# A change to a kernel

A Trainium2 kernel in raw Bass. Each change is traced through the code before it is run; then its result is given, and at the end why.

## The inputs

From the reference program:

~~~python
D_MODEL = 1024
BATCH = 1
SEQ = 256
DEPTH = 2
BLOCK = 128
A_WIDTH = D_MODEL // 2
A_HEAD_DIM = 64
A_HEADS = A_WIDTH // A_HEAD_DIM
A_KV_HEADS = A_HEADS // 4
WINDOW = 128
B_WIDTH = D_MODEL - A_WIDTH
SSM_GROUP = 16
SSM_GROUPS = B_WIDTH // SSM_GROUP
SSM_STATE = 64
DT_MIN = 0.001
DT_MAX = 0.1
C_WIDTH = D_MODEL
C_HEADS = A_HEADS
C_HEAD_DIM = C_WIDTH // C_HEADS
C_KV_HEADS = C_HEADS // 4
IDX_HEADS = 8
IDX_DIM = 64
TOPK_MAX = 256
NUM_BUCKETS = 32
REL_MAX_DIST = 1024
EPS = 1e-6
NEG_INF = -1e30
EVEN_SPLITS = (A_WIDTH, A_KV_HEADS * A_HEAD_DIM, A_KV_HEADS * A_HEAD_DIM, A_WIDTH, B_WIDTH, B_WIDTH)
ODD_SPLITS = (C_WIDTH, C_KV_HEADS * C_HEAD_DIM, C_KV_HEADS * C_HEAD_DIM, C_WIDTH,
              IDX_HEADS * IDX_DIM, IDX_DIM, IDX_HEADS)
N_EVEN = (DEPTH + 1) // 2
N_ODD = DEPTH // 2
GRID_W = 64
CTX_LEN = 256
N_MIXERS = 2
N_ATTN_LAYERS = (DEPTH + 1) // 2
N_SSM_LAYERS = DEPTH // 2
HEAD_DIM = 64
N_HEADS = D_MODEL // HEAD_DIM
N_KV_HEADS = N_HEADS // 4
def setup_inputs(seed=0):
    out = dict(first_inputs(seed))
    for name, value in second_inputs(seed + 1).items():
        if name != "x":
            out[name + "_2"] = value
    return out
def setup_inputs(seed=0):
    import zlib
    import numpy as np
    out = dict(_drawn_inputs(seed))
    spreads = {}
    factors = {'norm_g': 2.772,
     'ev_q_norm_g': 8.0,
     'ev_k_norm_g': 8.0,
     'ev_sinks': 4.818,
     'ev_ssm_log_dt': 3.976,
     'ev_ssm_a_re': 200.0,
     'ev_ssm_a_im': 4.087,
     'ev_ssm_b_re': 5.222,
     'ev_ssm_b_im': 5.128,
     'ev_ssm_c_re': 5.246,
     'ev_ssm_c_im': 5.494,
     'ev_glu_b': 8.0,
     'od_q_norm_g': 8.0,
     'od_k_norm_g': 8.0,
     'ada_b_2': 3.453,
     'norm_mix_g_2': 2.819,
     'norm_ffn_g_2': 2.704,
     'attn_sinks_2': 64.0,
     'ssm_conv_b_2': 64.0,
     'ssm_D_2': 120.782,
     'ssm_norm_g_2': 23.52}
    for name, (base, spread) in spreads.items():
        noise = np.random.default_rng([zlib.crc32(name.encode()), seed]).standard_normal(out[name].shape)
        drawn = base * np.exp(spread * noise) if base else spread * noise
        out[name] = __import__('jax').numpy.asarray(drawn.astype(out[name].dtype))
    for name, factor in factors.items():
        out[name] = (out[name] * factor).astype(out[name].dtype)
    return out
~~~

## The kernel

This version passes the check below. Parts that the changes do not touch are left out, as marked.

~~~python
import math
from contextlib import ExitStack
import numpy as np
import concourse.bass as bass
from concourse import mybir
F32 = mybir.dt.float32
BF16 = mybir.dt.bfloat16
F32R = mybir.dt.float32r
ACT = mybir.ActivationFunctionType
ALU = mybir.AluOpType
AX_X = mybir.AxisListType.X
P = 128
D = 1024
KT = D // P
L = 256
# ... lines 16 to 26 left out
FT = FF // P
FH = FT // 2
DI = 2048
DT_ = DI // P
GROUPS = 8
M_HEADS = 32
RING = 4
# ... lines 34 to 38 left out
PI2_B = round((TWO_PI - PI2_A) * 2 ** 20) / 2 ** 20
# ... lines 40 to 54 stand in the diff
    ("od_in", 24), ("qkv", 12), ("w_o", 8),
    ("ffn0a_in", 2 * FH), ("ffn0a_out", KT), ("ffn0b_in", 2 * FH), ("ffn0b_out", KT), ("ssm_dt", 1), ("ssm_in", 48),
    ("ffn1a_in", 2 * FH), ("ffn1a_out", KT), ("ffn1b_in", 2 * FH), ("ffn1b_out", KT),
]
LIN_TILES = [
# ... lines 60 to 73 left out
def bases(table):
    at, out = 0, {}
    for name, n in table:
        out[name] = at
        at += n
    return out
# ... lines 80 to 93 left out
    def link(self, ins):
        self.mark(ins)
        self.settle()
class Memory:
    def __init__(self, tensor, at=0):
        self.tensor, self.at = tensor, at
# ... lines 100 to 124 left out
def twice(ap):
    return ap.unsqueeze(1).to_broadcast([ap.shape[0], 2, ap.shape[1]])
def each(ap, n):
    return ap.unsqueeze(2).to_broadcast([ap.shape[0], ap.shape[1], n])
def program(nc, t):
    with ExitStack() as ctx:
        def sb(name, shape, dt=F32):
            return ctx.enter_context(nc.sbuf_tensor(name, shape, dt))
        sems = {}
        def sig(name):
# ... lines 135 to 141 stand in the diff
        ring = sb("ring", [P, RING, SLOT])
# ... lines 143 to 148 left out
        mod = sb("mod", [P, 2, 48, 2])
        modb = sb("modb", [P, 2, 48])
# ... lines 151 to 156 left out
        def places(*tensors):
            with ExitStack() as shared:
                return [shared.enter_context(nc.sbuf_tensor(n, s, dt)) for n, s, dt in tensors]
        arena, hn = places(("arena", [P, ARENA], F32), ("hn", [P, KT, 2 * L], F32))
        W_UNITS = 4
        hid_split, w_split, hn_hi, _, hn_lo = places(
# ... lines 163 to 165 left out
        _, od_hi, w_split_od = places(
            ("od_start", [P, 20480], F32), ("od_hi", [P, KT, L], F32R), ("w_split_od", [P, W_UNITS, 2, KT * P], F32R))
        od_lo = hn_lo[:, :, L:2 * L]
        _, rows_split, ident_split = places(
            ("rows_start", [P, 27648], F32), ("rows_split", [P, 2, L], F32R), ("ident_split", [P, 2 * M_HEADS], F32R))
        _, w_split_ssm = places(("ssm_start", [P, 18432], F32), ("w_split_ssm", [P, 2, 2, KT * P], F32R))
        whole_arena = sb("whole_arena", [P, ARENA + HN])
        lin = ctx.enter_context(nc.psum_tensor("lin", [P, RING, 2 * L], F32))
        aux = ctx.enter_context(nc.psum_tensor("aux", [P, AUX, 2 * L], F32))
        modp = ctx.enter_context(nc.psum_tensor("modp", [P, 2 * L], F32))
# ... lines 176 to 186 left out
        at = sq0_at = mem.at
        sq0 = mem.take(5, L)
        sq_end = mem.at
        mem.at = at
# ... lines 191 to 194 left out
        mem.at = max(end, sq_end)
# ... lines 196 to 206 left out
        mem.at = sq0_at + 5 * L
        c_tmp = [mem.take(SSM_TILES, STEPS, 16)]
        mem.at = sq0_at + 3 * EV_HEADS * P
# ... lines 210 to 253 left out
        at = mem.at
        sq1 = mem.take(10, L)
        end = mem.at
        mem.at = at
        pt1 = mem.take(OD_HEADS, 3 * P)
        mem.at = max(end, mem.at)
# ... lines 260 to 273 left out
        mem.at = 22528 + HN
# ... lines 275 to 280 left out
        at = mem.at
        xc = mem.take(DT_, L)
        mem.at = at
        state = mem.take(GROUPS, 2, L)
        bm = mem.take(GROUPS, 2 * L)
        cm = mem.take(GROUPS, L)
        x_tok = mem.take(QT, DI)
        at = mem.at
        xc_tok = mem.take(QT, DI)
        end = mem.at
        mem.at = at
        decay = [mem.take(2, 3 * L)]
        from_start = [mem.take(2, 2, L)]
        decay.append(mem.take(2, 3 * L))
        mem.at = end
# ... lines 296 to 319 left out
        def lin_count(tile):
            return tile + 1
        def full(eng, banks, tile, later=0):
            eng.wait_ge(sig(banks + "_full"), later + (lin_count(tile) if banks == "lin" else tile + 1))
# ... lines 324 to 326 left out
        def taken(eng, banks, tile, turns=0):
            sems_, n = (lin_free, RING) if banks == "lin" else (aux_free, AUX)
            eng.wait_ge(sems_[tile % n], turns + (tile // n + 1))
# ... lines 330 to 335 left out
        def cb_tile(g):
# ... lines 337 to 355 stand in the diff
        def by_power(ap, n):
# ... lines 357 to 361 left out
        def turn_u(act, own, quarters):
# ... lines 363 to 369 left out
            act.sem_inc(sig("u_turned"), 1)
        block = ctx.enter_context(nc.Block())
        @block.sync
# ... lines 373 to 380 stand in the diff
                        b, i = b + i * RING, 0
                    if b >= RING or not isinstance(i, int):
                        which, value = used[b - RING] if isinstance(i, int) else used[b]
# ... lines 384 to 390 stand in the diff
                    if b == RING + 1 and name == "ev_in":
                        sp.dma_start(kmat, t["kd"]).then_inc(sig("kd_in"), 16)
                    if b == RING + 2 and name == "ev_in":
                        for dst, const in ((pair[:], "pair"), (qk_g[:], "qk_g"), (sink[:], "sink"), (sc_c[:], "cc"),
                                           (glu_b[:], "glu_b"), (group_pick[:], "group_pick"), (modb[:], "modb"),
# ... lines 396 to 419 left out
        def chain(name):
            if name[:3] == "ssm":
                return "ssm_dt", w_split_ssm, 2, 0
            if name[:4] == "ffn1":
                return "ffn1a_in", w_split, W_UNITS, 0
            if name == "od_in":
# ... lines 426 to 435 stand in the diff
        def weights_hi(act, name, u):
            parts, w, b = unit(name, u)
            act.wait_ge(w_in[b % RING], 16 * (b // RING + 1))
            before = lin_of[name] + u - chain(name)[2]
            if before >= lin_of[chain(name)[0]]:
                full(act, "lin", before)
            act.activation(parts[:, 0], w, ACT.Copy).then_inc(sig("w_high"), 1)
        def weights_lo(dve, name, u):
            parts, w, _ = unit(name, u)
            dve.wait_ge(sig("w_high"), unit_of[name] + u + 1)
            dve.tensor_tensor(parts[:, 1], w, parts[:, 0].bitcast(F32), ALU.subtract).then_inc(sig("w_low"), 1)
        @block.gpsimd
        def _(pool):
# ... lines 449 to 476 left out
            taken(pool, "lin", lin_of["ffn0b_out"] + KT - 1)
            for dst, name in ((conv_w, "conv_w"), (tri, "tri")):
                pool.dma_start(dst, t[name]).then_inc(sig("ssm_in"), 16)
            def gate_y(n):
# ... lines 481 to 490 stand in the diff
                gate_y(n)
# ... lines 492 to 494 left out
        def ada_copies(act, first, n):
            for m in range(first, first + n):
                act.wait_ge(sig("ada_used"), 4 * m + 4)
# ... lines 498 to 504 stand in the diff
                if before is not None:
                    before(kt)
                if after is not None:
                    taken(act, "lin", lin_of[after] + kt)
                act.activation(hn[:, kt, 0:width], xres[:, kt, 0:width], ACT.Square).then_inc(sig("squares"), 1)
            if meanwhile is not None:
                meanwhile()
            tile = aux_of[f"norm{k}"]
            full(act, "aux", tile)
# ... lines 514 to 519 stand in the diff
                    act.wait_ge(sig("scaled"), KT * nth + kt + 1)
                    for s in range(width // L):
                        cols = hn[:, kt, s * L:(s + 1) * L]
                        by = mod[:, layer, chunk * KT + kt, s:s + 1]
                        if split:
                            act.activation(hn_hi[:, kt, s * L:(s + 1) * L], cols, ACT.Identity, bias=by)
                        ins = act.activation(cols, cols, ACT.Identity, bias=by)
                    ins.then_inc(sig("shifted" if split else "hn_ready"), 1)
# ... lines 528 to 540 left out
            full(act, "aux", tile)
            frees(act.activation(head_roots[:, 0:n], aux[:, tile % AUX, 0:n], ACT.Sqrt, scale=scale, bias=eps[:]),
                  "aux", tile)
# ... lines 544 to 549 left out
                full(dve, "aux", tile)
# ... lines 551 to 554 left out
                    frees(ins, "aux", tile)
# ... lines 556 to 558 left out
                full(act, "aux", tile)
                frees(act.activation(dst(m), src(aux[:, tile % AUX]), ACT.Copy), "aux", tile)
# ... lines 561 to 578 left out
        def second_block_scalar(act, own):
            full(act, "aux", aux_of["out1"] + 7)
# ... lines 581 to 587 stand in the diff
                if n + W_UNITS < 12:
                    weights_hi(act, "qkv", n + W_UNITS)
# ... lines 590 to 593 left out
            for i in range(AT_HEADS + 2):
# ... lines 595 to 603 left out
                            frees(ins, "aux", tile)
# ... lines 605 to 612 left out
                if 8 <= i < 11:
                    weights_hi(act, "w_o", i - 8)
            full(act, "lin", output_tile(7))
# ... lines 616 to 622 stand in the diff
                weights_hi(act, "ssm_dt", 0)
                weights_hi(act, "ssm_in", 0)
            act_norm(act, 4, 2 * L, "ffn0b_out", (1, 0, 2), True, first_weights)
            weights_hi(act, "ssm_in", 1)
            weights_hi(act, "ssm_in", 2)
            act.wait_ge(sig("dt_abs"), 1)
            own.link(act.activation(dt_tmp, dt_tmp, ACT.Exp, scale=-1.0))
# ... lines 630 to 632 left out
                tile = lin_of["ssm_in"] + n
# ... lines 634 to 651 left out
                full(act, "aux", tile)
                frees(act.activation(state[:, g].rearrange("p a b -> p (a b)"), aux[:, tile % AUX, :], ACT.Copy),
                      "aux", tile)
# ... lines 655 to 658 left out
            for h in range(M_HEADS):
                between, since = decay[h // 2 % 3][:, h % 2], from_start[h // 2 % 3][:, h % 2]
# ... lines 661 to 664 left out
                for d, qt, lo_, hi_, at in (parts[0], parts[3]):
                    own.mark(act.activation(between[:, at:at + L], aux[:, tile % AUX, d * L:(d + 1) * L], ACT.Relu,
                                            bias=cols_g[:, 0, qt, d * 32 + h:d * 32 + h + 1]))
                own.settle()
# ... lines 669 to 683 stand in the diff
        def turned_copies(eng, name, n, dst, per_row, parity, copy):
            for q in range(parity, n, 2):
                tile = aux_of[name] + q
                full(eng, "aux", tile)
                out, src = dst[:, q // per_row, (q % per_row) * 2 * L:(q % per_row + 1) * 2 * L], aux[:, tile % AUX, :]
                frees(copy(out, src, ACT.Copy) if parity == 0 else copy(out, src), "aux", tile)
        def normed(dve, k, width, a, shifted=False, split=None):
            def low(kt):
                dve.wait_ge(sig("shifted"), KT * split + kt + 1)
# ... lines 693 to 695 left out
            taken(dve, "aux", tile)
            dve.reciprocal(rcol[:, 0:width // P], rcol[:, 0:width // P]).then_inc(sig("rms"), 1)
            full(dve, "aux", tile + 1)
            for kt in range(KT):
                for s in range(width // L):
                    cols = slice(s * L, (s + 1) * L)
# ... lines 702 to 710 left out
            frees(dve.tensor_copy(rcol[:, 0:1], rcol[:, 0:1]), "aux", tile + 1)
# ... lines 712 to 734 left out
                full(dve, "aux", tile)
# ... lines 736 to 743 left out
                    in1=add, op0=ALU.mult, op1=ALU.add), "aux", tile)
                if n in (1, 5):
                    for m in range(2 if n == 1 else 3):
                        taken(dve, "aux", tile - m)
                    maxima(dve, own, layer, n // 4, logits, stats, sinks)
        def gated_tile(dve, tile, n, layer, chunk, parts):
            full(dve, "lin", tile)
            for s in range(parts):
                cols = slice(s * L, (s + 1) * L)
# ... lines 753 to 761 left out
        def modulated(dve, own, k, width, layer, chunk, split=None):
# ... lines 763 to 784 left out
        def convolve(dve, own, n):
            tile = lin_of["ssm_in"] + n
# ... lines 787 to 796 left out
            own.link(dve.scalar_tensor_tensor(out=dst[:, :, 1:L], in0=src[:, :, 0:L - 1], scalar=w(0),
# ... lines 798 to 808 stand in the diff
                weights_lo(dve, "qkv", u)
# ... lines 810 to 819 left out
                full(dve, "aux", tile)
                frees(tt(rope_tmp, aux[:, tile % AUX].rearrange("p (a b) -> p a b", a=2), twice(rope_cs[:, 1, :]),
                         ALU.mult), "aux", tile)
                own.link(tt(part, part, twice(rope_cs[:, 0, :]), ALU.mult))
                taken(dve, "aux", tile)
                own.link(tt(part, part, rope_tmp, ALU.add))
            dve.sem_inc(sig("roped"), 1)
# ... lines 827 to 830 left out
                        full(dve, "aux", tile)
# ... lines 832 to 857 left out
            weights_lo(dve, "w_o", 3)
            for n in range(KT):
                weights_lo(dve, *(("w_o", n + W_UNITS) if n < W_UNITS else ("ffn0a_in", n - W_UNITS)))
                gated_tile(dve, lin_of["w_o"] + n, n, 0, 2, 2)
# ... lines 862 to 867 stand in the diff
            modulated(dve, own, 4, 2 * L, 1, 0, 2)
            weights_lo(dve, "ssm_in", 1)
            tile = lin_of["ssm_dt"]
# ... lines 871 to 886 left out
            dve.wait_ge(sig("ssm_in"), 32)
# ... lines 888 to 931 left out
            for i in range(DT_ + 3):
# ... lines 933 to 935 left out
                    full(dve, "aux", tile)
# ... lines 937 to 945 left out
                    frees(tt(c[:, 2, P:L], products[:, 3 * P:4 * P], tri[:, 1], ALU.mult), "aux", tile)
                for h in range(2 * i, 2 * i + 2) if i < DT_ else ():
                    tile = bc_tile(h)
                    full(dve, "aux", tile)
# ... lines 950 to 955 left out
                for h in range(2 * i - 2, 2 * i) if 1 <= i <= DT_ else ():
                    taken(dve, "aux", cb_tile(h // 4))
                    dve.wait_ge(sig("decays"), h + 1)
                    for d, qt, lo_, hi_, at in parts:
                        m = decay[(i - 1) % 3][:, h % 2, at:at + hi_ - lo_]
# ... lines 961 to 966 stand in the diff
            inverses(dve, "y_norm", 2 * GROUPS)
            for n in range(DT_):
                tile = aux_of["over_y_norm"] + n // 4
                full(dve, "aux", tile)
                ins = stt(out=ys[:, n], in0=ys[:, n], scalar=ssm_cols[:, 1, n:n + 1],
# ... lines 972 to 981 stand in the diff
        def _(act):
# ... lines 983 to 1009 left out
                    tile = lin_of["ev_in"] + n
# ... lines 1011 to 1037 left out
            for h in range(2):
                tile = aux_of["s5_y"] + h
                full(act, "aux", tile)
# ... lines 1041 to 1046 left out
                late = u_parts[:, 2 * h:2 * h + 2, :, 2:4]
# ... lines 1048 to 1061 stand in the diff
                act.wait_ge(sig("hn_ready"), KT + kt + 1)
                act.activation(od_hi[:, kt, :], hn[:, kt, 0:L], ACT.Copy).then_inc(sig("od_high"), 1)
            for m in range(2, W_UNITS):
                weights_hi(act, "od_in", m)
            into = [ki] + [qi[:, n] for n in range(4)] + [k1[:, n] for n in range(2)] + \
                [v1[:, n] for n in range(2)] + [q1[:, n] for n in range(8)] + [gate1[:, n] for n in range(8)]
            for n, dst in enumerate(into):
                tile = lin_of["od_ki"] + n
# ... lines 1070 to 1078 left out
                if n >= 6 and n % 2 == 0 and (n - 6) // 2 < 6:
                    m = (n - 6) // 2
                    tile = aux_of["index"] + m
                    full(act, "aux", tile)
# ... lines 1083 to 1101 stand in the diff
            own = Count(dve, sig("dve_own"))
# ... lines 1103 to 1163 left out
            for n in range(2):
                rows, cols = group_rows(n)
# ... lines 1166 to 1174 left out
            dve.sem_inc(sig("b_ready"), 1)
# ... lines 1176 to 1189 left out
            dve.sem_inc(sig("c_ready"), 1)
# ... lines 1191 to 1232 left out
            for h in range(2):
# ... lines 1234 to 1245 left out
                dve.sem_inc(sig("s5_x"), 1)
# ... lines 1247 to 1251 left out
                full(dve, "aux", tile)
# ... lines 1253 to 1259 left out
                full(dve, "aux", tile)
                frees(tt(cat[:, n, :], aux[:, tile % AUX, 0:L], gate_a[:, n, :], ALU.mult), "aux", tile)
            for n in range(4):
                tile = lin_of["glu"] + 2 * n
# ... lines 1264 to 1278 left out
            full(dve, "aux", tile)
            frees(ts(wi, aux[:, tile % AUX, 0:16].rearrange("p (a b) -> p a b", a=2), OD_HEADS ** -0.5, None,
                     ALU.mult), "aux", tile)
            taken(dve, "aux", tile)
# ... lines 1283 to 1312 left out
            for n in range(8):
# ... lines 1314 to 1319 stand in the diff
        def _(pe):
# ... lines 1321 to 1325 left out
                pe.wait_ge(sems_[tile % n], tile // n)
# ... lines 1327 to 1333 stand in the diff
                    pe.wait_ge(w_in[b % RING], (i + (b // RING + 1)) * 16)
                    for j in range(tiles):
                        tile = tile0 + k * tiles + j
                        bank = tile % RING
                        if not isinstance(i, int) or tile + i * RING * tiles >= RING:
                            pe.wait_ge(lin_free[bank], i * tiles + tile // RING)
                        for kt in range(kts):
                            at = (j * kts + kt) * m
                            if norm is not None and isinstance(i, int) and i == k == j == 0:
                                pe.wait_ge(sig("hn_ready"), KT * norm + kt + 1)
# ... lines 1344 to 1349 left out
            def split_unit(name, u, kts, x, width, m=P, waits=None):
                parts, _, _ = unit(name, u)
                tile = lin_of[name] + u
                begin("lin", tile)
                pe.wait_ge(sig("w_low"), unit_of[name] + u + 1)
                for kt in range(kts):
                    if waits is not None:
# ... lines 1357 to 1367 left out
            def ada_groups(n):
                pe.wait_ge(sig("ada_copied"), n + 1)
                for j in range(2):
                    at = L + 16 * n + 8 * j
                    ins = mm(modp[:, at:at + 8], ada_sb[:, j * P:(j + 1) * P], group_pick[:], start=True, stop=True)
# ... lines 1373 to 1384 stand in the diff
                        for q in range(4):
                            at = (4 * part + q) * L
                            ins = mm(modp[32 * q:32 * q + 32, 0:L], sc_c[:, kt, :], ring[:, b % RING, at:at + L],
                                     start=kt == 0, stop=kt == KT - 1)
                    ins.then_inc(sig("ada_used"), 1)
                ada_at[0] += blocks
            def head_sums(name, groups, parts, src, squares=None):
                tile = aux_of[name]
                begin("aux", tile)
# ... lines 1394 to 1408 left out
                        begin("aux", tile)
# ... lines 1410 to 1419 left out
            def norm(k, width, between=None):
                tile = aux_of[f"norm{k}"]
                begin("aux", tile)
                pe.wait_ge(sig("square_sums"), k + 1)
                for n in range(width // P):
                    ins = mm(aux[:, tile % AUX, n:n + 1], hn[:, 0, n * P:(n + 1) * P], ones[:, 0:1], start=True, stop=True)
                fills(ins, "aux")
                if between is not None:
                    between()
                begin("aux", tile + 1)
                pe.wait_ge(sig("rms"), k + 1)
                for n in range(width // P):
                    ins = mm(aux[:, (tile + 1) % AUX, n * P:(n + 1) * P], rcol[:, n:n + 1].to_broadcast([P, P]),
                             ident[:], start=True, stop=True)
                fills(ins, "aux")
# ... lines 1435 to 1439 left out
            def ev_in(first, end):
# ... lines 1441 to 1444 left out
                        tile = lin_of["ev_in"] + 2 * n + j
# ... lines 1446 to 1457 left out
                begin("aux", tile)
# ... lines 1459 to 1471 left out
                    begin("aux", tile)
# ... lines 1473 to 1480 left out
                begin("aux", tile)
# ... lines 1482 to 1496 left out
                begin("aux", tile)
# ... lines 1498 to 1508 left out
                begin("aux", tile)
# ... lines 1510 to 1522 left out
                    begin("aux", tile)
# ... lines 1524 to 1533 left out
                    begin("aux", tile)
# ... lines 1535 to 1547 left out
            for j in range(4):
                tile = aux_of["out0"] + j
                begin("aux", tile)
                for s in range(2):
                    h = j + 4 * s
                    taken(pe, "aux", aux_of["probs0"] + h)
                    rows = slice(64 * s, 64 * s + 64)
                    mm(aux[rows, tile % AUX, 0:L], v_tok[:, 0, rows], pt[:, h, 0:L], start=True, stop=False)
# ... lines 1556 to 1569 stand in the diff
                begin("aux", tile)
                taken(pe, "lin", lin_of["od_ki"])
# ... lines 1572 to 1575 left out
            def index(n):
                if not 2 <= n < 8:
                    return
                m = n - 2
                tile = aux_of["index"] + m
                begin("aux", tile)
                if m == 0:
                    taken(pe, "lin", lin_of["od_in"] + 3)
                qt, heads, width = index_heads(m)
                for q, h in enumerate(heads):
                    ins = mm(aux[:, tile % AUX, q * width:(q + 1) * width],
                             half(qi[:, h // 2, qt * P:(qt + 1) * P], h % 2), half(ki, h % 2)[:, 0:width],
                             start=True, stop=True)
                fills(ins, "aux")
            def between(n):
# ... lines 1591 to 1616 stand in the diff
                taken(pe, "aux", aux_of["probs1"] + h)
                cols = slice((h // 4) * P, (h // 4 + 1) * P)
                mm(aux[:, tile % AUX, 0:L], v_tok1[:, 0, cols], pt1[:, h, 0:L], start=True, stop=False)
                ins = mm(aux[:, tile % AUX, P:L], v_tok1[:, 1, cols], pt1[:, h, L:3 * P], start=False, stop=True)
                fills(ins, "aux")
            for n in range(AUX):
# ... lines 1623 to 1629 stand in the diff
                taken(pe, "lin", lin_of["qkv"] + 11 - n)
            for n in range(5):
                tile = aux_of["rope"] + n
                begin("aux", tile)
                part = (k2 if n == 0 else q2[:, 2 * n - 2:2 * n])[:, :, 0:L]
                fills(mm(aux[:, tile % AUX, :], rope_perm, part, start=True, stop=True), "aux")
            for n in range(2):
                tile = aux_of["v_tok2"] + n
                begin("aux", tile)
# ... lines 1639 to 1644 left out
            for i in range(AT_HEADS + 3):
# ... lines 1646 to 1650 left out
                        begin("aux", tile)
                        mm(aux[:, tile % AUX, :], q[:, qt * P:(qt + 1) * P], k, start=True, stop=False)
                        cut = slice((1 - qt) * P, (2 - qt) * P)
                        fills(mm(aux[:, tile % AUX, cut], ident_b, mask_b2[:, qt, :], start=False, stop=True), "aux")
                    tile = score_tile(i, 2)
                    begin("aux", tile)
# ... lines 1657 to 1660 left out
                if i >= 4 and i % 2 == 0:
# ... lines 1662 to 1667 left out
                    for tokens_, kts in ((slice(0, L), range(4)), (slice(L, 2 * L), range(4, 6))):
                        for kt in kts:
                            for s in range(2):
                                rows = slice(64 * s, 64 * s + 64)
                                cols = slice((n // 4) * P + 64 * s, (n // 4) * P + 64 * s + 64)
# ... lines 1673 to 1689 left out
            for n in range(8):
# ... lines 1691 to 1697 stand in the diff
                    split_linear(f"ffn{n}{'ab'[half_]}_out", FH, lambda kt: (hid_split[:, 0, kt, 0:width],
# ... lines 1699 to 1704 stand in the diff
            for tile in range(48):
                width = 2 * L if tile < 24 else L
                split_unit("ssm_in", tile, KT, lambda kt: (hn_hi[:, kt, 0:width], hn_lo[:, kt, 0:width]), width)
            pe.wait_ge(sig("dt_rows"), 1)
            tile = aux_of["ssm_rows"]
            begin("aux", tile)
# ... lines 1711 to 1719 left out
                    begin("aux", tile)
# ... lines 1721 to 1732 left out
                begin("aux", tile)
# ... lines 1734 to 1739 left out
            turn("x_tok", 8, 4, lambda n: ys[:, n, :])
# ... lines 1741 to 1746 stand in the diff
                        tile = cb_tile(g)
                        begin("aux", tile)
# ... lines 1749 to 1754 left out
                        begin("aux", tile)
# ... lines 1756 to 1761 left out
                if i >= 2:
# ... lines 1763 to 1766 left out
                    pe.wait_ge(sig("c_decayed"), 2 * n + 2)
# ... lines 1768 to 1791 left out
def layout(i):
# ... lines 1793 to 1797 left out
    o["ev_in"] = host_tiles(np.concatenate([u, k, v, q[:, pair_q], ga[:, pair_q], gb], axis=1), 2)
    w = i["ev_w_out"][0]
    o["ev_out"] = host_tiles(np.concatenate([w[:512][pair_q], w[512:]]), 2)
    w = i["ev_glu_w"][0]
    o["glu"] = host_tiles(np.concatenate([w[:, s * 512 + n * P:s * 512 + (n + 1) * P] for n in range(4) for s in range(2)],
                                         axis=1), 4)
    w = i["od_w_in"][0]
    q, k, v, g, qi, ki, wi = np.split(w, np.cumsum([1024, 256, 256, 1024, 512, 64]), axis=1)
    small = np.concatenate([ki, wi], axis=1).reshape(KT, P, SMALL)
    o["od_small"] = small.transpose(1, 0, 2).reshape(1, P, KT * SMALL)
    o["od_in"] = host_tiles(np.concatenate([qi, k, v, q, g], axis=1), 2)
# ... lines 1809 to 1816 stand in the diff
    o["cc"] = np.concatenate([cc, np.zeros((P, KT, 30), np.float32)], axis=2)
    o["group_pick"] = (np.arange(P)[:, None] == (32 * np.arange(4)[:, None] + np.arange(2)).reshape(1, 8)).astype(np.float32)
    twice_ = lambda g: np.concatenate([g, g])
    o["qk_g"] = np.stack([twice_(i["ev_q_norm_g"][0]), twice_(i["ev_k_norm_g"][0]), i["od_q_norm_g"][0],
# ... lines 1821 to 1838 left out
    o["qkv"] = host_tiles(np.concatenate([k, v, q[:, slots]], axis=1), 2)
    o["w_o"] = host_tiles(i["attn_w_o_2"][0][slots], 2)
# ... lines 1841 to 1845 left out
        for half, at in (("a", 0), ("b", FH)):
            o[f"ffn{n}{half}_in"] = into[at:at + FH]
            o[f"ffn{n}{half}_out"] = host_tiles(i["ffn_w_down_2"][n][at * P:(at + FH) * P], 1)
    z, xs, bm, cm, dt = np.split(i["ssm_w_in_2"][0], np.cumsum([DI, DI, 1024, 1024]), axis=1)
    o["ssm_in"] = host_tiles(np.concatenate([bm, xs, cm, z], axis=1), 2)
    o["ssm_dt"] = dt.reshape(KT, P, 64).transpose(1, 0, 2).reshape(1, P, KT * 64)
    o["ssm_out"] = host_tiles(i["ssm_w_out_2"][0], 1)
    taps = np.concatenate([i["ssm_conv_w_2"][0], i["ssm_conv_b_2"]])
    xs, bm, cm = np.split(taps, [DI, DI + 1024], axis=1)
# ... lines 1855 to 1892 left out
~~~

## The check

Each version is built for the chip and then run in the instruction-level simulator with its race detector on. The run must end, and the outputs must be finite and agree with the reference within bounds. A version can fail by a data race, a semaphore race, a deadlock, NaN or inf, wrong values, a read of memory that it has not written, or a refusal by the build. The simulator fills memory that was never written with NaN and refuses most reads of bytes that still belong to an earlier tile.

## Change 1, to the kernel above

~~~diff
--- before.py
+++ after.py
@@ -40,15 +40,17 @@
 PI2_C = TWO_PI - PI2_A - PI2_B
 SMALL = 64 + OD_HEADS
 STREAM = [
-    ("ev_in", 9, 2 * KT * P), ("ada0", 8, 2 * KT * P), ("glu", 2, 4 * 4 * P), ("ev_out", 4, 2 * KT * P),
-    ("ada1", 8, 2 * KT * P), ("od_small", 1, KT * SMALL), ("od_in", 24, 2 * KT * P), ("ada2", 20, 2 * KT * P),
-    ("od_out", 4, 2 * KT * P), ("qkv", 6, 2 * KT * P), ("w_o", 4, 2 * KT * P),
-    ("ffn0a_in", FH, 2 * KT * P), ("ffn0a_out", KT, FH * P), ("ffn0b_in", FH, 2 * KT * P), ("ffn0b_out", KT, FH * P),
-    ("ssm_dt", 1, KT * 2 * M_HEADS), ("ssm_in", 24, 2 * KT * P), ("ssm_out", KT, DT_ * P),
-    ("ffn1a_in", FH, 2 * KT * P), ("ffn1a_out", KT, FH * P), ("ffn1b_in", FH, 2 * KT * P), ("ffn1b_out", KT, FH * P),
+    ("ev_in", 9, 2 * KT * P), ("glu", 2, 4 * 4 * P), ("ev_out", 4, 2 * KT * P), ("ada", 4, 2 * KT * P),
+    ("od_small", 1, KT * SMALL), ("od_in", 12, 2 * KT * P), ("ada", 20, 2 * KT * P), ("od_out", 4, 2 * KT * P),
+    ("qkv", 2, 2 * KT * P), ("ada", 4, 2 * KT * P), ("qkv", 4, 2 * KT * P), ("w_o", 4, 2 * KT * P),
+    ("ffn0a_in", 2, 2 * KT * P), ("ada", 4, 2 * KT * P), ("ffn0a_in", FH - 2, 2 * KT * P),
+    ("ffn0a_out", KT, FH * P), ("ffn0b_in", FH, 2 * KT * P), ("ffn0b_out", KT, FH * P),
+    ("ssm_dt", 1, KT * 2 * M_HEADS), ("ssm_in", 1, 2 * KT * P), ("ada", 2, 2 * KT * P), ("ssm_in", 23, 2 * KT * P),
+    ("ada", 10, 2 * KT * P), ("ssm_out", KT, DT_ * P),
+    ("ffn1a_in", 2, 2 * KT * P), ("ada", 4, 2 * KT * P), ("ffn1a_in", FH - 2, 2 * KT * P),
+    ("ffn1a_out", KT, FH * P), ("ffn1b_in", FH, 2 * KT * P), ("ffn1b_out", KT, FH * P),
 ]
 SLOT = 2 * KT * P
-ADA_AT = {"ada0": 0, "ada1": 8, "od_in": 16, "ada2": 28}
 STEPS = 4
 CHUNKS = L // STEPS
 SPLIT = [
@@ -135,7 +137,11 @@
             if name not in sems:
                 sems[name] = ctx.enter_context(nc.semaphore(name))
             return sems[name]
-        block_of = bases([(n, c) for n, c, _ in STREAM])
+        blocks_of, b = {}, 0
+        for name, n, _ in STREAM:
+            blocks_of.setdefault(name, []).extend(range(b, b + n))
+            b += n
+        block_of = {name: blocks[0] for name, blocks in blocks_of.items()}
         lin_of = bases(LIN_TILES)
         aux_of = bases(AUX_TILES)
         unit_of = bases(SPLIT)
@@ -337,19 +343,20 @@
             return aux_of["ssm_heads"] + 5 * g
         def bc_tile(h):
             return aux_of["ssm_heads"] + 5 * (h // 4) + 1 + h % 4
-        used = []
+        used, seen = [], {}
         for name, n, _ in STREAM:
-            if name == "od_in":
-                used += [("ada_used", ADA_AT[name] + m // 2 + 1) if m % 2 else ("w_low", unit_of[name] + m + 2)
-                         for m in range(n)]
-            elif name in unit_of:
-                used += [("w_low", unit_of[name] + dict(SPLIT)[name] // n * (m + 1)) for m in range(n)]
-            elif name[:3] == "ada":
-                used += [("ada_used", ADA_AT[name] + m + 1) for m in range(n)]
-            else:
-                stage = {"od_small": "od_ki"}.get(name, name)
-                tiles = dict(LIN_TILES)[stage] // n
-                used += [("lin_full", lin_count(lin_of[stage] + tiles * (m + 1) - 1)) for m in range(n)]
+            first = seen.get(name, 0)
+            seen[name] = first + n
+            count = len(blocks_of[name])
+            for m in range(first, first + n):
+                if name in unit_of:
+                    used.append(("w_low", unit_of[name] + dict(SPLIT)[name] // count * (m + 1)))
+                elif name == "ada":
+                    used.append(("ada_used", m + 1))
+                else:
+                    stage = {"od_small": "od_ki"}.get(name, name)
+                    tiles = dict(LIN_TILES)[stage] // count
+                    used.append(("lin_full", lin_count(lin_of[stage] + tiles * (m + 1) - 1)))
         def index_heads(m):
             return (1, (m % 2 + 4 * (m // 2), m % 2 + 4 * (m // 2) + 2), L) if m < 4 else \
                 (0, range(m - 4, OD_HEADS, 2), P)
@@ -373,8 +380,10 @@
         def _(sp):
             for n in range(4):
                 sp.dma_start(xres[:, 2 * n:2 * n + 2, 0:L], t["x"][:, 2 * n:2 * n + 2]).then_inc(sig(f"x_in{n}"), 16)
+            b0, loaded = 0, {}
             for name, n, cols in STREAM:
-                first = block_of[name]
+                first, skip = b0, loaded.get(name, 0)
+                b0, loaded[name] = b0 + n, skip + n
                 def load(i, k):
                     b = first + k
                     if isinstance(i, int):
@@ -384,7 +393,7 @@
                         if not isinstance(i, int):
                             value = value + (i - 1) * (used[b + RING][1] - used[b][1])
                         sp.wait_ge(sig(which), value)
-                    at = b - first + i * RING
+                    at = skip + b - first + i * RING
                     source = t[name][at] if isinstance(i, int) else \
                         t[name][bass.ds(at, 1)].rearrange("a p n -> p (a n)")
                     sp.dma_start(ring[:, b % RING, 0:cols], source).then_inc(w_in[b % RING], 16)
@@ -426,10 +435,9 @@
                 return name, w_split_od, W_UNITS, 0
             return ("qkv", w_split, W_UNITS, 0) if name == "qkv" else ("w_o", w_split, W_UNITS, 1)
         def unit(name, u):
-            n, cols = next((n, c) for x, n, c in STREAM if x == name)
-            every = 2 if name == "od_in" else 1
-            per_block = dict(SPLIT)[name] // n * every
-            b, cols = block_of[name] + u // per_block * every, cols // per_block
+            n, cols = len(blocks_of[name]), next(c for x, _, c in STREAM if x == name)
+            per_block = dict(SPLIT)[name] // n
+            b, cols = blocks_of[name][u // per_block], cols // per_block
             first, memory, places_, shift = chain(name)
             parts = memory[:, (unit_of[name] + u - unit_of[first] + shift) % places_, :, 0:cols]
             return parts, ring[:, b % RING, u % per_block * cols:(u % per_block + 1) * cols], b
@@ -481,10 +489,6 @@
                 taken(pool, "lin", lin_of["ssm_y"] + n)
                 nc.gpsimd.tensor_tensor(ys[:, n], ys[:, n], zs[:, n], ALU.mult).then_inc(sig("y_gated"), 1)
             for h in range(M_HEADS):
-                taken(pool, "aux", bc_tile(h))
-                since = from_start[h // 2 % 3][:, h % 2]
-                nc.gpsimd.tensor_tensor(since, since, twice(cm[:, h // 4, :]), ALU.mult)\
-                    .then_inc(sig("c_decayed"), 1)
                 if h % 2 and h >= 9:
                     gate_y(h // 2 - 4)
             for n in range(DT_ - 4, DT_):
@@ -498,7 +502,7 @@
                 if m:
                     act.wait_ge(sig("ada_summed"), m)
                 act.activation(ada_sb[:], modp[:, 0:L], ACT.Copy).then_inc(sig("ada_copied"), 1)
-        def act_norm(act, k, width, after=None, shift=None, split=False, meanwhile=None, before=None):
+        def act_norm(act, k, width, after=None, shift=None, split=False, meanwhile=None, before=None, later=None):
             for kt in range(KT):
                 if k == 0 and kt % 2 == 0:
                     act.wait_ge(sig(f"x_in{kt // 2}"), 16)
@@ -514,6 +518,8 @@
             n = width // P
             frees(act.activation(rcol[:, 0:n], aux[:, tile % AUX, 0:n], ACT.Sqrt, scale=1.0 / D, bias=eps[:]), "aux",
                   tile)
+            if later is not None:
+                ada_copies(act, later, 1)
             if shift is not None:
                 layer, chunk, nth = shift
                 for kt in range(KT):
@@ -581,7 +587,7 @@
             for u in range(W_UNITS):
                 weights_hi(act, "qkv", u)
             act.wait_ge(sig("ctx_in"), 16)
-            act_norm(act, 2, 2 * L, "od_out", (0, 0, 0), True)
+            act_norm(act, 2, 2 * L, "od_out", (0, 0, 0), True, later=6)
             into = [k2[:, n] for n in range(2)] + [v2[:, n] for n in range(2)] + [q2[:, n] for n in range(8)]
             for n, dst in enumerate(into):
                 tile = lin_of["qkv"] + n
@@ -616,7 +622,7 @@
             weights_hi(act, "w_o", 3)
             def next_weights(n):
                 weights_hi(act, *(("w_o", n + W_UNITS) if n < W_UNITS else ("ffn0a_in", n - W_UNITS)))
-            act_norm(act, 3, 2 * L, "w_o", (0, 3, 1), True, before=next_weights)
+            act_norm(act, 3, 2 * L, "w_o", (0, 3, 1), True, before=next_weights, later=7)
             ffn_scalar(act, 0, 2 * L)
             def first_weights():
                 full(act, "lin", lin_of["ffn0b_out"] + KT - 1)
@@ -669,15 +675,18 @@
                 act.activation(between, between, ACT.Exp, scale=-1.0).then_inc(sig("decays"), 1)
                 frees(act.activation(since.rearrange("p a b -> p (a b)"), aux[:, tile % AUX, :], ACT.Exp, scale=-1.0),
                       "aux", tile)
+                if h in (4, 20):
+                    ada_copies(act, 8 + h // 16, 1)
                 if h % 2 and h >= 13:
                     square_y(h // 2 - 6)
+            ada_copies(act, 10, 1)
             for n in range(DT_ - 6, DT_):
                 square_y(n)
             roots(act, "y_norm", 2 * GROUPS, 1.0 / L)
             taken(act, "aux", aux_of["y_norm"])
             for u in range(W_UNITS):
                 weights_hi(act, "ffn1a_in", u)
-            act_norm(act, 5, L, "ssm_out", (1, 3, 3), True)
+            act_norm(act, 5, L, "ssm_out", (1, 3, 3), True, later=11)
             ffn_scalar(act, 1, L)
             act_norm(act, 6, L, "ffn1b_out")
         parts = ((0, 0, 0, L, 0), (0, 1, P, L, L), (1, 0, 0, P, 3 * P), (1, 1, 0, L, 4 * P))
@@ -798,11 +807,16 @@
                                               in1=dst[:, :, 1:L], op0=ALU.mult, op1=ALU.add))
             frees(dve.scalar_tensor_tensor(out=dst[:, :, 0:L - 1], in0=src[:, :, 1:L], scalar=w(2),
                                            in1=dst[:, :, 0:L - 1], op0=ALU.mult, op1=ALU.add), "lin", tile)
+        def modulations(dve, own, first, n):
+            dve.wait_ge(sig("ada_summed"), first + n)
+            tiles = slice(8 * first, 8 * (first + n))
+            own.link(dve.tensor_tensor(
+                mod[:].rearrange("p a b c -> p (a b) c")[:, tiles],
+                modp[:, L:L + 192].rearrange("p (a b) -> p a b", b=2)[:, tiles],
+                each(modb[:].rearrange("p a b -> p (a b)")[:, tiles], 2), ALU.add))
+            dve.sem_inc(sig("mod_read"), 1)
         def second_block_vector(dve, own):
             tt, ts, stt = dve.tensor_tensor, dve.tensor_scalar, dve.scalar_tensor_tensor
-            dve.wait_ge(sig("ada_summed"), 12)
-            own.link(tt(mod[:].rearrange("p a b c -> p (a b) c"), modp[:, L:L + 192].rearrange("p (a b) -> p a b", b=2),
-                        each(modb[:].rearrange("p a b -> p (a b)"), 2), ALU.add))
             own.mark(dve.tensor_copy(nsink2[:, 0, :], nsink2_in[:]))
             own.mark(ts(nsink2[:, 1, :], nsink2_in[:], -1.0, None, ALU.mult))
             for u in range(W_UNITS):
@@ -862,6 +876,7 @@
             for n in range(RING):
                 taken(dve, "lin", lin_of["w_o"] + KT - 1 - n)
             modulated(dve, own, 3, 2 * L, 0, 3, 1)
+            modulations(dve, own, 6, 2)
             ffn_vector(dve, 0, 2 * L)
             weights_lo(dve, "ssm_dt", 0)
             weights_lo(dve, "ssm_in", 0)
@@ -961,6 +976,9 @@
                         ins = stt(out=m, in0=m, scalar=cols_g[:, 1, qt, d * 32 + h:d * 32 + h + 1],
                                   in1=cb[:, h // 4 % 2, at // L, at % L:at % L + hi_ - lo_], op0=ALU.mult, op1=ALU.mult)
                     ins.then_inc(sig("mixed"), 1)
+                    taken(dve, "aux", bc_tile(h))
+                    since = from_start[(i - 1) % 3][:, h % 2]
+                    tt(since, since, twice(cm[:, h // 4, :]), ALU.mult).then_inc(sig("c_decayed"), 1)
                 if 3 <= i < DT_ + 2:
                     y_out(i - 3)
             y_out(DT_ - 1)
@@ -972,10 +990,12 @@
                           in1=aux[:, tile % AUX, n // 2 % 2 * L:(n // 2 % 2 + 1) * L], op0=ALU.mult, op1=ALU.mult)
                 if n % 4 == 3:
                     frees(ins, "aux", tile)
+            modulations(dve, own, 8, 3)
             gated_add(dve, own, "ssm_out", 1, 2, 1)
             for u in range(W_UNITS):
                 weights_lo(dve, "ffn1a_in", u)
             modulated(dve, own, 5, L, 1, 3, 3)
+            modulations(dve, own, 11, 1)
             ffn_vector(dve, 1, L)
             normed(dve, 6, L, lambda kt, s: g2[:, 4, kt:kt + 1])
         @block.scalar
@@ -1048,14 +1068,12 @@
                 frees(act.activation(late, late, ACT.Gelu_apprx_tanh), "aux", tile)
             copies(act, "probs0", EV_HEADS, lambda ps: ps[:, 0:3 * P], lambda h: pt[:, h, :])
             ev_tiles(14, 18)
-            ada_copies(act, 0, 2)
             for n in range(4):
                 tile = lin_of["glu"] + 2 * n + 1
                 full(act, "lin", tile)
                 frees(act.activation(qa[:, n], lin[:, tile % RING, 0:L], ACT.Sigmoid, bias=glu_b[:, 4 + n:5 + n]),
                       "lin", tile)
-            act_norm(act, 1, L, "ev_out", meanwhile=lambda: ada_copies(act, 2, 1))
-            ada_copies(act, 3, 1)
+            act_norm(act, 1, L, "ev_out", later=0)
             for m in range(2):
                 weights_hi(act, "od_in", m)
             for kt in range(KT):
@@ -1083,19 +1101,17 @@
                     if m >= 2:
                         act.wait_ge(sig("rel_used"), m - 1)
                     frees(act.activation(rel[:, m % 2], aux[:, tile % AUX], ACT.Relu, scale=64 ** -0.5), "aux", tile)
-                if n >= 8 and n % 8 == 0:
-                    ada_copies(act, 3 + n // 8, 1)
             taken(act, "lin", lin_of["od_in"] + 23)
             own.mark(act.activation(sq1[:, 0:2, :], k1, ACT.Square))
             act.activation(sq1[:, 2:10, :], q1, ACT.Square).then_inc(sig("squares_qk1"), 1)
-            ada_copies(act, 7, 1)
+            ada_copies(act, 1, 1)
             roots(act, "kq_norm1", 20, 1.0 / P)
             copies(act, "v_tok1", 1, lambda ps: ps, lambda n: v_tok1.rearrange("p a b -> p (a b)"))
-            ada_copies(act, 8, 2)
+            ada_copies(act, 2, 2)
             softmax_exps(act, own, 1, (lh0, lh1), small, False)
-            ada_copies(act, 10, 1)
+            ada_copies(act, 4, 1)
             copies(act, "probs1", OD_HEADS, lambda ps: ps[:, 0:3 * P], lambda h: pt1[:, h, :])
-            ada_copies(act, 11, 1)
+            ada_copies(act, 5, 1)
             second_block_scalar(act, own)
         @block.vector
         def _(dve):
@@ -1314,6 +1330,7 @@
                 tile = aux_of["out1"] + n
                 full(dve, "aux", tile)
                 frees(tt(q1[:, n, :], aux[:, tile % AUX, 0:L], gate1[:, n, :], ALU.mult), "aux", tile)
+            modulations(dve, own, 0, 6)
             add_to_x("od_out")
             second_block_vector(dve, own)
         @block.tensor
@@ -1327,7 +1344,7 @@
             def fills(ins, banks):
                 ins.then_inc(sig(banks + "_full"), 1)
             def linear(name, stage, tiles, kts, rhs, width=L, m=P, norm=None, ready=None):
-                count = dict((x, y) for x, y, _ in STREAM)[name]
+                count = len(blocks_of[name])
                 first, tile0 = block_of[name], lin_of[stage]
                 def one(i, k):
                     b = first + k
@@ -1373,12 +1390,11 @@
                 ins.then_inc(sig("ada_summed"), 1)
             def ada(blocks):
                 for n in range(ada_at[0], ada_at[0] + blocks):
-                    b = block_of["ada0"] + n if n < 8 else block_of["ada1"] + n - 8 if n < 16 else \
-                        block_of["od_in"] + 2 * (n - 16) + 1 if n < 28 else block_of["ada2"] + n - 28
+                    b = blocks_of["ada"][n]
                     if n == 0:
                         pe.wait_ge(sig("silu_c"), 1)
-                    elif n % 4 == 0:
-                        ada_groups(n // 4 - 1)
+                    if n in (24, 32, 44):
+                        pe.wait_ge(sig("mod_read"), (24, 32, 44).index(n) + 1)
                     pe.wait_ge(w_in[b % RING], 16 * (b // RING + 1))
                     for part in range(2):
                         kt = n % 4 * 2 + part
@@ -1556,14 +1572,14 @@
                     ins = mm(aux[rows, tile % AUX, P:L], v_tok[:, 1, rows], pt[:, h, L:3 * P], start=False, stop=True)
                 fills(ins, "aux")
             ev_in(7, 9)
-            ada(8)
             for h in range(2):
                 taken(pe, "aux", aux_of["s5_y"] + h)
             linear("glu", "glu", 4, 4, lambda kt: u[:, kt, :])
             pe.wait_ge(sig("cat_ready"), 4)
             linear("ev_out", "ev_out", 2, KT, lambda kt: cat[:, kt, :])
-            ada(4)
-            norm(1, L, between=lambda: ada(4))
+            ada(2)
+            norm(1, L, between=lambda: ada(2))
+            ada_groups(0)
             linear("od_small", "od_ki", 1, KT, lambda kt: hn[:, kt, 0:L], m=SMALL, norm=1)
             def wi_tokens():
                 tile = aux_of["wi"]
@@ -1591,26 +1607,30 @@
                 if n == 0:
                     wi_tokens()
                 index(n)
-                ada(1)
             for n in range(12):
                 for m in (2 * n, 2 * n + 1):
                     split_unit("od_in", m, KT, lambda kt: (od_hi[:, kt, :], od_lo[:, kt, :]), L,
                                waits=("od_low", 0) if m == 0 else None)
                 between(n)
             ada(4)
+            ada_groups(1)
             pe.wait_ge(sig("squares_qk1"), 1)
             head_sums("kq_norm1", [[n] for n in range(10)], 1, lambda n: sq1[:, n, :])
             ada(2)
             head_rows("kq_norm1", 10, 1)
             tokens("v_tok1", lambda n: v1[:, n], 2)
             ada(2)
+            ada_groups(2)
             for n in range(5):
                 taken(pe, "aux", aux_of["over_kq_norm1"] + n)
             scores(1, lambda h, qt: q1[:, h, qt * P:(qt + 1) * P], lambda h: k1[:, h // 4, :])
-            ada(8)
+            ada(4)
+            ada_groups(3)
+            ada(4)
+            ada_groups(4)
             transposed_probs(1, (lh0, lh1))
             ada(4)
-            ada_groups(11)
+            ada_groups(5)
             for h in range(OD_HEADS):
                 tile = aux_of["out1"] + h
                 begin("aux", tile)
@@ -1623,7 +1643,9 @@
                 taken(pe, "aux", aux_of["out1"] + OD_HEADS - 1 - n)
             linear("od_out", "od_out", 2, KT, lambda kt: q1[:, kt, :])
             both = slice(0, 2 * L)
-            norm(2, 2 * L)
+            ada(2)
+            norm(2, 2 * L, between=lambda: ada(2))
+            ada_groups(6)
             split_linear("qkv", KT, lambda kt: (hn_hi[:, kt, :], hn_lo[:, kt, :]), 2 * L, ("hn_ready", KT * 2))
             pe.wait_ge(sig("at_in"), 48)
             for n in range(RING):
@@ -1691,7 +1713,9 @@
                 taken(pe, "lin", output_tile(n))
             split_linear("w_o", KT, lambda kt: (hn_hi[:, kt, :], out_lo[:, kt, :]), 2 * L)
             def feed_forward(n, k, width):
-                norm(k, width)
+                ada(2)
+                norm(k, width, between=lambda: ada(2))
+                ada_groups(7 if n == 0 else 11)
                 for half_ in range(2):
                     split_linear(f"ffn{n}{'ab'[half_]}_in", KT, lambda kt: (hn_hi[:, kt, 0:width], hn_lo[:, kt, 0:width]),
                                  width, ("hn_ready", KT * k) if half_ == 0 else None)
@@ -1699,6 +1723,7 @@
                                                                           hid_split[:, 1, kt, 0:width]),
                                  width, ("hid_ready", n * FT + half_ * FH))
             feed_forward(0, 3, 2 * L)
+            ada(2)
             norm(4, 2 * L)
             split_unit("ssm_dt", 0, KT, lambda kt: (hn_hi[:, kt, :], hn_lo[:, kt, :]), 2 * L, 2 * M_HEADS,
                        ("hn_ready", KT * 4))
@@ -1741,6 +1766,10 @@
             for n in range(AUX):
                 taken(pe, "aux", aux_of["x_tok"] + 7 - n)
             for i in range(DT_ + 2):
+                if i in (5, 12, 16):
+                    ada_groups((5, 12, 16).index(i) + 8)
+                if i < 2 or 5 <= i < 9 or 12 <= i < 16:
+                    ada(1)
                 if i < DT_:
                     g = i // 2
                     if i % 2 == 0:
@@ -1809,8 +1838,7 @@
     o["od_out"] = host_tiles(i["od_w_out"][0], 2)
     ada = np.concatenate([i["ada_w_2"][n].reshape(4, 2, P, 6, 2, 4, P).transpose(3, 0, 2, 1, 5, 4, 6).reshape(24, P, KT * L)
                           for n in range(2)])
-    o["ada0"], o["ada1"], o["ada2"] = ada[0:8], ada[8:16], ada[28:48]
-    o["od_in"] = np.stack([o["od_in"], ada[16:28]], axis=1).reshape(24, P, KT * L)
+    o["ada"] = ada
     o["gcol"] = columns(i["norm_g"])
     o["modb"] = columns(i["ada_b_2"])
     cc = np.stack([i["c_2"][0], i["c_ctx_2"]]).reshape(2, KT, P).transpose(2, 1, 0)
~~~

### Trace

1. The diff in order.
- STREAM: `ada0/1/2` become one "ada" name in seven runs (4, 20, 4, 4, 2, 10, 4); `od_in` becomes 12 blocks; `qkv`, `ffn0a_in`, `ssm_in`, `ffn1a_in` are split in two.
- `blocks_of`, `block_of`, `used`/`seen`, SP's `skip`, and `unit`: ring indices and release values.
- Pool loses the `c_decayed` multiply; DVE gains it.
- `act_norm(later=)` and moved `ada_copies`: modp columns 0:L, `ada_sb`.
- `modulations(first, n)` replaces the single mod write: modp columns L and up, `mod`, `mod_read`.
- PE `ada`, `ada_groups`, `norm(between=)`, `feed_forward` and the SSM loop: the modp bank.
- Host layout: `o["ada"]`, unstacked `od_in`.

2. Block counts. The runs sum to 4+20+4+4+2+10+4 = 48, which is the two layers' 24 rows each. PE consumes 2+2 around norm 1, 4+2+2+4+4+4 = 20 (n to 23), 2+2 (to 27), 2+2 (to 31), 2 before norm 4 (33), then i = 0,1 (35), 5..8 (39), 12..15 (43), and 2+2 (47). The stream order matches each of these places.

3. SP indices. Absolute blocks: ev_in 0–8, glu 9–10, ev_out 11–14, ada 15–18, od_small 19, od_in 20–31, ada 32–51, od_out 52–55, qkv 56–57, ada 58–61, qkv 62–65. For the second qkv run `skip` = 2, so `at = skip + b - first` gives DRAM rows 2..5. In a register loop the release value steps by `used[b + RING][1] - used[b][1]` inside one run, and one run has a uniform step (2 for `w_low`, 1 for `ada_used`). Unit 4 of qkv maps to `blocks_of["qkv"][2]` = 62, which is the row loaded. For od_in, two units a block give `w_low` unit+2(m+1), and the slice is `KT*P` columns, the width of `w_split_od`. Any use of these names in the omitted SP lines cannot be checked.

4. Can the ring starve PE in a norm? Block 60 goes into slot 0 and needs block 56 released, that is qkv units 0 and 1 in `w_low`; 61 needs units 2 and 3. ACT runs `weights_hi(act, "qkv", u)` for 0..3 before `act_norm(2)`, and DVE runs the lows before normed 2. PE's first `ada(2)` uses 58 and 59, over od_out's 54 and 55, already multiplied. Norm 3 is alike: ffn0a_in units 0..3 are split in `next_weights` at n = 4..7, before the squares end. For norm 4 the two ada blocks follow ssm_dt and ssm_in's first, so they occupy slots freed by ffn0b_out. For norm 5, ffn1a_in units 0..3 are likewise split ahead of the norm by both engines.

5. Does `norm` with a middle `ada(2)` cycle with ACT? PE fills the sum tile, then runs `ada(2)`, then waits `rms`. ACT takes the square root, frees the tile, then in `ada_copies(act, later, 1)` waits `ada_used` 4m+4, which `ada(2)` supplies without ACT. PE's `ada_groups` comes after the norm and waits `ada_copied` m+1, while ACT copies before its shift loop. No cycle.

6. Since `ada` no longer calls `ada_groups` itself, every multiple of four must be preceded by its group. n=4 follows groups(0), 8 groups(1), 12 groups(2), 16 groups(3), 20 groups(4), 24 groups(5), 28 groups(6), 32 groups(7), 36 groups(8) at i=5, 40 groups(9) at i=12, 44 groups(10) at i=16. Each group's wait on the copy orders ACT's read of modp before PE's next write there. The Trainium skill's PSUM page says a start clears written bits over the whole bank and touched quadrants; no group falls inside a four-block accumulation, so no partial sum loses its bits, and column data stay.

7. DVE reads modp while PE or ACT could touch the same bank: are they apart? `modulations(0,6)` waits `ada_summed` 6; PE's next modp write, n=24, waits `mod_read` 1. `(6,2)` waits 8, and n=32 waits 2. `(8,3)` waits 11, and n=44 waits 3. `(11,1)` has no later writer. The `dve.sem_inc` follows `own.link`, which marks and settles the read. ACT's next copy waits for `ada_used` beyond those guarded blocks, so ACT is behind the same gate. The collision rule on that page is met.

8. Contents: group m is tiles 8m..8m+7, so layer m//6, chunk m%6. Layer 0 is whole before norm 2; layer 1 chunks 0 and 1 come before `modulated(..., 1, 0, 2)`; 2, 3, 4 before the ssm_out gate and norm 5; chunk 5 before `ffn_vector(dve, 1, L)`. ACT's biases from `mod` follow `scaled`, signalled by DVE later.

9. Odd-layer waits. After od_in, PE runs n=4..7 and groups(1); ACT copies 1 after `squares_qk1`. ACT's copy 3 needs `ada_used` 16, after scores, whose consumers printed are on DVE. groups(4) needs copy 4, after `softmax_exps`, before transposed_probs; the exps use scores, and the transposes come later. groups(5) follows ACT's probs1 copies. These close.

10. The SSM loop. Could groups(10) at i=16 hang? It needs copy 10, placed after ACT's h=31. Head 31's bc tile is filled by PE at i=15, and ACT's square_y there reaches n=9, whose y PE made at i=11. `ada_used` 44 comes at i=15. Copy 8 after h=4 needs 36, met at i=1; copy 9 after h=20 needs 40, met at i=8, and `ada_summed` 9, met at i=5. Closed on the printed waits.

11. Moved multiply. DVE at i handles h = 2i-2, 2i-1; h//2 = i-1, so `from_start[(i - 1) % 3]` is ACT's slot. `taken(dve, "aux", bc_tile(h))` waits for the `frees` attached to the Exp that writes `since`; `decays` alone would have been too early. `cm` was read by Pool under this same wait, and the wait transitively follows PE's use of C. PE needs `c_decayed` 2n+2 for n=i-2, produced at DVE's i-1. DVE's own `y_out(i-3)` needs PE's earlier trip. Operands are SBUF, both starting at partition 0.

12. Pool lost those waits: does `gate_y` read `zs` or `ys` early? It still waits `taken(pool, "lin", lin_of["ssm_y"] + n)`, given by DVE's y_out after a PE product that needed `c_decayed`, itself after ACT's head exps, which follow ACT's earlier SSM input work. Closed.

13. Weighing: no printed line fails. The riskiest access is DVE's mid-stream read of modp against PE's next ada matmul; `pe.wait_ge(sig("mod_read"), (24, 32, 44).index(n) + 1)` closes it. The remaining risk is the omitted SP and SSM lines. The forecast is a pass.

Verdict before the run: it passes the check (chance of passing: 82 in 100).

### Result

The version passed the check. It also gave the right result on a Trainium2 chip.

## Why change 1 passed

A near version failed with a data race:

~~~text
PsumBankConflict: PSUM bank conflict (core 0): DVE READ(modp) and the earlier PE WRITE(modp) both use PSUM bank 7, partitions 0-31, and nothing orders them: the earlier instruction is PE instruction #1556 and engine DVE is only synchronized with PE instructions through #1551.
Prior Instruction I-7315 :  PE Matmult out=[dt.float32@modp_set:[[512, 32], [1, 256]]] in=[dt.float32@ring_set+5120:[[8192, 128], [1, 256]], dt.float32@sc_c_set+32:[[256, 128], [1, 32]]] start_tensor_calc=False stop_tensor_calc=False tile_size=(128, 32) tile_position=(0, 0) 
[cut]
~~~

From that version to this one (the hunks that bear on the fault; 5 others are left out):

~~~diff
--- before.py
+++ after.py
@@ -814,7 +815,7 @@
                 modp[:, L:L + 192].rearrange("p (a b) -> p a b", b=2)[:, tiles],
                 each(modb[:].rearrange("p a b -> p (a b)")[:, tiles], 2), ALU.add))
+            dve.sem_inc(sig("mod_read"), 1)
         def second_block_vector(dve, own):
             tt, ts, stt = dve.tensor_tensor, dve.tensor_scalar, dve.scalar_tensor_tensor
-            modulations(dve, own, 0, 6)
             own.mark(dve.tensor_copy(nsink2[:, 0, :], nsink2_in[:]))
             own.mark(ts(nsink2[:, 1, :], nsink2_in[:], -1.0, None, ALU.mult))
@@ -876,8 +877,8 @@
                 taken(dve, "lin", lin_of["w_o"] + KT - 1 - n)
             modulated(dve, own, 3, 2 * L, 0, 3, 1)
+            modulations(dve, own, 6, 2)
             ffn_vector(dve, 0, 2 * L)
             weights_lo(dve, "ssm_dt", 0)
             weights_lo(dve, "ssm_in", 0)
-            modulations(dve, own, 6, 2)
             modulated(dve, own, 4, 2 * L, 1, 0, 2)
             weights_lo(dve, "ssm_in", 1)
@@ -1330,4 +1331,5 @@
                 full(dve, "aux", tile)
                 frees(tt(q1[:, n, :], aux[:, tile % AUX, 0:L], gate1[:, n, :], ALU.mult), "aux", tile)
+            modulations(dve, own, 0, 6)
             add_to_x("od_out")
             second_block_vector(dve, own)
@@ -1392,4 +1394,6 @@
                     if n == 0:
                         pe.wait_ge(sig("silu_c"), 1)
+                    if n in (24, 32, 44):
+                        pe.wait_ge(sig("mod_read"), (24, 32, 44).index(n) + 1)
                     pe.wait_ge(w_in[b % RING], 16 * (b // RING + 1))
                     for part in range(2):
~~~

`modp` is one PSUM bank. PE accumulates ada matmuls in columns `0:L`, and DVE's `modulations` reads sums from column `L` on. The columns are disjoint, but the Trainium skill's PSUM page says a TensorE write and a VectorE read of one bank and quadrant collide whatever the columns. DVE's wait on `ada_summed` orders it only after earlier PE writes; it does not hold back PE's next ada matmul.

The near version had no such hold. Its message pairs a DVE read of modp with a PE write at `ring_set+5120` and `sc_c_set+32`. With 2048-column slots that is slot 2, part 1, so `kt` 1, which makes `n` a multiple of 4. Block 58, used for `n` = 24, sits in slot 2, so the pair is likely `modulations(dve, own, 0, 6)`, then called in `second_block_vector` after `add_to_x("od_out")`, against `ada(2)` before norm 2.

This version adds `dve.sem_inc(sig("mod_read"), 1)` after the linked read, and `pe.wait_ge(sig("mod_read"), (24, 32, 44).index(n) + 1)` before those blocks. It also moves the read ahead of `add_to_x("od_out")`, and `modulations(dve, own, 6, 2)` ahead of `ffn_vector`. ACT's next copies of `modp` wait for `ada_used` counts that only gated blocks reach.

The trace in hindsight. The forecast was right. Step 7 decided it: it paired each read with the next write (24, 32, 44) and named the closing wait, the place where the near version raced. Step 3's "2 for `w_low`" holds for the runs that go through a register loop, not for every `w_low` run: `ffn0a_out` has KT units in KT blocks, so its step is 1; each run is still uniform. Steps 3, 9, 10, 11 and 12 rested partly on left-out SP, softmax and SSM lines. The pass shows no deadlock from the new gates and no race reported on `c_decayed` after its move to DVE. The chip run gave the right result as well.

To carry over. When PE starts a new accumulation in a PSUM bank that DVE still reads, even at other columns, look for a wait on PE that follows DVE's read; DVE's wait on earlier PE work does not hold back the next write.
